# A change to a kernel

A Trainium2 kernel in raw Bass. Each change is traced through the code before it is run; then its result is given, and at the end why.

## The inputs

From the reference program:

~~~python
D_MODEL = 1024
BATCH = 1
SEQ = 256
DEPTH = 1
CHUNK = 64
N_MEM = 256
EPS = 1e-6
NEG_INF = -1e30
N_NORMS = 6
BRANCH_DIM = D_MODEL // 2
N_BRANCH = 3
HEAD_DIM = 64
A_Q_HEADS = BRANCH_DIM // HEAD_DIM
A_KV_HEADS = 2
A_GROUP = A_Q_HEADS // A_KV_HEADS
A_Q_DIM = A_Q_HEADS * HEAD_DIM
A_KV_DIM = A_KV_HEADS * HEAD_DIM
WINDOW = 128
WINDOW_CHUNKS = WINDOW // CHUNK
ATT_BLOCK = 128
SGU_CHUNK = 128
SGU_GROUPS = 4
SGU_DIM = BRANCH_DIM
SGU_GROUP_DIM = SGU_DIM // SGU_GROUPS
POOL_WINDOWS = (2, 4, 8, 16)
POOL_GROUPS = 4
POOL_DIM = BRANCH_DIM
POOL_GROUP_DIM = POOL_DIM // POOL_GROUPS
IN_SIZES = (A_Q_DIM, A_KV_DIM, A_KV_DIM, SGU_DIM, SGU_DIM, POOL_DIM, N_BRANCH * D_MODEL)
IN_DIM = A_Q_DIM + 2 * A_KV_DIM + 2 * SGU_DIM + POOL_DIM + N_BRANCH * D_MODEL
MEM_HEADS = 4
MEM_HEAD_DIM = 128
MEM_DIM = MEM_HEADS * MEM_HEAD_DIM
D_FF = 4 * D_MODEL
DEPTH_2 = 2
N_A = DEPTH_2 // 2
N_B = DEPTH_2 - N_A
N_HEADS = D_MODEL // HEAD_DIM
N_META = 16
BLOCK = 128
CONV_WIDTH = 3
def setup_inputs(seed=0):
    out = dict(first_inputs(seed))
    for name, value in second_inputs(seed + 1).items():
        if name != "x":
            out[name + "_2"] = value
    return out
def setup_inputs(seed=0):
    import zlib
    import numpy as np
    out = dict(_drawn_inputs(seed))
    spreads = {}
    factors = {'attn_sinks': 8.0,
     'norm_mix_g_2': 5.196,
     'norm_ffn_g_2': 4.959,
     'ffn_conv_b_2': 8.0,
     'rw_w1_2': 8.0,
     'rw_w2_2': 8.0,
     'rw_a0_2': 4.356,
     'rw_a1_2': 4.645,
     'rw_a2_2': 4.725,
     'rw_lnx_g_2': 64.0,
     'rw_lnx_b_2': 64.0,
     'kv_norm_g_2': 26.658,
     'final_norm_g_2': 8.082}
    for name, (base, spread) in spreads.items():
        noise = np.random.default_rng([zlib.crc32(name.encode()), seed]).standard_normal(out[name].shape)
        drawn = base * np.exp(spread * noise) if base else spread * noise
        out[name] = __import__('jax').numpy.asarray(drawn.astype(out[name].dtype))
    for name, factor in factors.items():
        out[name] = (out[name] * factor).astype(out[name].dtype)
    return out
~~~

## The kernel

This version passes the check below. Parts that the changes do not touch are left out, as marked.

~~~python
from contextlib import ExitStack
from dataclasses import dataclass
import numpy as np
import concourse.bass as bass
from concourse import mybir
ALU = mybir.AluOpType
ACT = mybir.ActivationFunctionType
F32 = mybir.dt.float32
AX_X = mybir.AxisListType.X
P = 128
D = 1024
KT = D // P
S = 256
META = 16
# ... lines 15 to 21 left out
N_QKV, N_SU, N_SV, N_PC, N_GATE = 6, 4, 4, 4, 24
# ... lines 23 to 91 left out
class Chain:
    def __init__(self, eng, sem):
        self.eng, self.sem, self.n, self.loop = eng, sem, 0, None
    def __call__(self, ins):
        ins.then_inc(self.sem, 1)
        self.n += 1
        self.eng.wait_ge(self.sem, self.n if self.loop is None else self.loop * self.per + self.n)
    def enter(self, index, per):
        self.loop, self.per, self.base = index, per, self.n
# ... lines 101 to 110 left out
    def wait(self, eng, name, it=None):
# ... lines 112 to 119 left out
    def wait(self, eng, name, n=1):
# ... lines 121 to 168 left out
def program(nc, stream, x_t, mem_t, meta_t, cols_d, consts_d, sinks_d, ws_t, b_sp, w_pool,
            w1_d, a1_d, g1_d, w2_d, a2_d, g2_d, out_t):
    with ExitStack() as ctx:
        def sem(name):
            return ctx.enter_context(nc.semaphore(name))
        ring = ctx.enter_context(nc.sbuf_tensor("ring", [P, RING, BLK], F32))
        consts = ctx.enter_context(nc.sbuf_tensor("consts", [P, N_CONSTS], F32))
        cols = ctx.enter_context(nc.sbuf_tensor("cols", [P, N_COLS], F32))
        res = ctx.enter_context(nc.sbuf_tensor("res", [P, KT, L], F32))
        small = ctx.enter_context(nc.sbuf_tensor("small", [P, 64], F32))
        rs = ctx.enter_context(nc.sbuf_tensor("rs", [P, L], F32))
        width = (212863 // 4) - (RING * BLK + N_CONSTS + N_COLS + KT * L + 64 + L) - 16
        width -= width % 8
        arena = ctx.enter_context(nc.sbuf_tensor("arena", [P, width], F32))
        ps = ctx.enter_context(nc.psum_tensor("ps", [P, 8, 512], F32))
        def const(name, rows=P):
            a, b = CONST_AT[name]
            return consts[0:rows, a:b]
        def col(name, k, rows=P):
            return cols[0:rows, COLS[name] + k:COLS[name] + k + 1]
        def col_wide(name, k, n, t):
            a = COLS[name] + k
            return cols[:, a:a + n].unsqueeze(2).to_broadcast([P, n, t])
        def over(a, n):
            return a.unsqueeze(1).to_broadcast([P, n, a.shape[1]])
        ident = const("ident")
# ... lines 195 to 201 left out
        qkv = one.take(N_QKV, S)
        su, sv = one.take(4, S), one.take(4, S)
# ... lines 204 to 206 left out
        sc1, sc0 = one.take(8, 2 * P), one.take(8, P)
# ... lines 208 to 215 left out
        memn = one.take(KT, S)
# ... lines 217 to 219 left out
        y1 = arena[:, one.at:one.at + KT * S].rearrange("p (a b) -> p a b", a=KT)
        win_a, win_b = one.take(4, L), one.take(4, L)
# ... lines 222 to 232 left out
        tmp = one.take(4, S)
# ... lines 234 to 244 left out
        ld_c, ld_m, ld_s = sem("ld_consts"), sem("ld_mem"), sem("ld_small")
# ... lines 246 to 248 left out
        act_chain, dve_chain, pool_chain = sem("act_chain"), sem("dve_chain"), sem("pool_chain")
        init_done = sem("init_done")
        x_scaled, mem_added = sem("x_scaled"), sem("mem_squares_added")
        ld_cols, ld_rest = sem("ld_cols"), sem("ld_rest")
# ... lines 253 to 255 left out
        sqd, summed, rooted, normed = sem("squared"), sem("summed"), sem("rooted"), sem("normed")
        at_s, at_m, at_p, at_n = sem("at_scores"), sem("at_max"), sem("at_exp"), sem("at_norm")
        at_t, at_tc = sem("at_turned"), sem("at_turned_copied")
        gates_up = sem("gates_up")
# ... lines 260 to 271 left out
        halves, normed0, up_sq = sem("half_blocks_used"), sem("mem_normed"), sem("up_squared")
# ... lines 273 to 294 left out
        ARM_PAIRS, GATES = 6, 12
        IN_PAIRS = ARM_PAIRS + GATES
# ... lines 297 to 523 left out
        def second_sync(sp):
            for i in range(4):
                sp.wait_ge(final, i + 1)
                sp.dma_start(out_t[:, 2 * i:2 * i + 2, :], hf[:, 2 * i:2 * i + 2, META:L]).then_inc(stored, 16)
            sp.wait_ge(stored, 16 * 4)
        def second_tensor(pe, mm, tiles, total):
            def squares_at(i):
                if i < 3:
                    pe.wait_ge(sq_part, i + 1)
                else:
                    pe.wait_ge(sqd, 4)
# ... lines 535 to 552 left out
            pe.wait_ge(rooted, 9)
# ... lines 554 to 601 left out
            seven_products(pe, mm, "rw_k", lambda: pe.wait_ge(ev["lora"], GB + 16))
# ... lines 603 to 665 left out
            def total_of(i, bank):
# ... lines 667 to 670 left out
                mm(gps(bank, L - at.start), const("mean"), sqb[:, 7, at], False, True).then_inc(summed, 1)
            def ffn(name, i, before):
# ... lines 673 to 675 left out
                for m in range(F2):
                    if m in CHAINED:
                        if m == 3:
                            pe.wait_ge(rooted, 10 + i)
# ... lines 680 to 698 left out
                seven_products(pe, mm, down, lambda: pe.wait_ge(ev[up], GB + 2 * F2))
# ... lines 700 to 709 left out
            seven_products(pe, mm, "sb_q", lambda: pe.wait_ge(ev["sb_k"], GB + 8))
# ... lines 711 to 720 left out
        def seven_products(pe, mm, name, second=None, only=None, within=None):
# ... lines 722 to 772 left out
        def keep_first_product(act, name, i):
            y = SEVEN[name]
            act.wait_ge(products, 3 * y.pair(i) + (3 if y.place[2][0] == y.place[1][0] and not y.chained else 1))
            if y.taken(i) > 0:
                act.wait_ge(ev[name], y.taken(i))
            nc.scalar.copy(QUADS[name][y.turn(i)][:, 0, 0:y.t], product_at(y, i, 1)).then_inc(p1_kept, 1)
# ... lines 779 to 806 left out
        def x_sums(link, tt, name, at=slice(None), scaled=False, count=True):
# ... lines 808 to 815 left out
        def seven_vector(dve, tt, name, quads, then=None, ready=1):
# ... lines 817 to 826 left out
        def chunk_tensor(pe, mm, value):
# ... lines 828 to 948 left out
            def centre_a(i):
                if i == 0:
                    pe.wait_ge(o_copied, NC - 1)
                mm(ps[:, BANK_A[i], 0:2 * TA], const("centre"), r_y[:, 2 * i:2 * i + 2, PART_A]).then_inc(y_pe.sem, 1)
# ... lines 953 to 1059 left out
            mm(ps[:, 0, :], const("centre"), r_y[:, :, PART_B]).then_inc(y_pe.sem, 1)
# ... lines 1061 to 1067 left out
        def value_tile(pe, mm, j, k0=0, k1=KT):
# ... lines 1069 to 1134 left out
        def second_scalar(act, link, f, root):
            cp = nc.scalar.copy
            for i in range(4):
                act.wait_ge(res_up, i + 1)
                f(xm[0][:, 2 * i:2 * i + 2, :], res[:, 2 * i:2 * i + 2, :], ACT.Square).then_inc(
# ... lines 1140 to 1169 left out
            for i in range(4):
                if i == 3:
                    nc.scalar.preload_act_table_set("natural_log_exp_and_others")
                    act.wait_ge(decays_summed, 1)
                    f(ep, cum, ACT.Exp).then_inc(decays_up, 1)
                    f(en, cum, ACT.Exp, scale=-1.0).then_inc(decays_up, 1)
                    f(epre, epre, ACT.Exp).then_inc(decays_up, 1)
# ... lines 1177 to 1217 left out
        def residual_scalar(act, f, name, gain, seven):
            for j in range(KT):
# ... lines 1220 to 1223 left out
                f(sqb[:, j, at], res[:, j, at], ACT.Square).then_inc(res_sq, 1)
                f(hf[:, j, at], res[:, j, at], ACT.Copy, scale=col(gain[0], gain[1] + j)).then_inc(res_scaled, 1)
        def ffn_scalar(act, f, root, name, layer, which):
# ... lines 1227 to 1231 left out
            for m in range(F2):
# ... lines 1233 to 1235 left out
                for s in (2 * m, 2 * m + 1):
                    act.wait_ge(ev[name + "_up"], GB + s + 1)
                    act.wait_ge(ffm, m0 + m + 1)
                    f(cu[:, s % 4, :], uu[:, s % 4, :], ACT.Identity, scale=cols[:, wc + s:wc + s + 1],
                      bias=cols[:, bc + s:bc + s + 1]).then_inc(ffc, 1)
# ... lines 1241 to 1246 left out
        def chunk_scalar(act, link, last_value):
# ... lines 1248 to 1285 left out
            def squared_a(i):
                y_pe.wait(act, "centred_a", i + 1)
                f(y_sq[:, 2 * i:2 * i + 2, PART_A], ps[:, BANK_A[i], 0:2 * TA].rearrange("p (n t) -> p n t", n=2),
                  ACT.Square).then_inc(y_act.sem, 1)
            def inverse(name, bank, part, t):
                y_pe.wait(act, "sum_" + name)
                link(f(s16a[:, part], ps[:, bank, 0:t], ACT.Ln, bias=gn_eps_c, scale=1.0 / 64))
                f(s16a[:, part], s16a[:, part], ACT.Exp, scale=-0.5).then_inc(y_act.sem, 1)
# ... lines 1294 to 1342 left out
            f(y_sq[:, :, PART_B], ps[:, 0, :].rearrange("p (n t) -> p n t", n=KT), ACT.Square).then_inc(y_act.sem, 1)
            inverse("b", 4, PART_B, TB)
        def stick_scalar(act, f, t):
            if t < KT:
# ... lines 1347 to 1352 left out
                f(e, e, ACT.Exp, scale=-1.0).then_inc(k_soft, 1)
                act.wait_ge(k_soft, 3 * t + 2)
                f(e, e, ACT.Ln, bias=one_c).then_inc(k_soft, 1)
            if 1 <= t <= KT:
                act.wait_ge(k_arg, t)
                f(ee[(t - 1) % 3], zs[(t - 1) % 2], ACT.Exp).then_inc(k_w, 1)
        def second_vector(dve, link, v, tt, stt, ts, inverse_root, take):
# ... lines 1360 to 1466 left out
            def gate(name, src, part, ns):
# ... lines 1468 to 1495 left out
            def quads_to_res(name, i, which, queries=False):
# ... lines 1497 to 1502 left out
                def add_squares(j):
                    dve.wait_ge(res_sq, 8 * which + j)
# ... lines 1505 to 1533 left out
            def quads_scaled(name, i, dst):
# ... lines 1535 to 1547 left out
                tt(dst, dst, over(rs[:, at], 2), ALU.mult).then_inc(ev[name], 2)
# ... lines 1549 to 1578 left out
            for j in range(2):
                dve.wait_ge(used, FIRST["sb_k"] + j + 1)
                tt(kT[:, j, :], gps(4 + j), rs[:, 0:L], ALU.mult).then_inc(ev["sb_k"], 1)
# ... lines 1582 to 1604 left out
            for i in range(4):
                part = hf[:, 2 * i:2 * i + 2, META:L]
                tt(part, part, over(rs[:, META - K0:L2], 2), ALU.mult).then_inc(final, 1)
        def ffn_vector(dve, link, tt, stt, name, layer, quads_chained):
# ... lines 1609 to 1614 left out
            for m in range(F2):
                if m in CHAINED:
                    quads_chained(up, m, uu[:, (2 * m) % 4:(2 * m) % 4 + 2, :])
                else:
                    for s in (2 * m, 2 * m + 1):
                        dve.wait_ge(used, b + s + 1)
                        tt(uu[:, s % 4, :], gps(3 + 4 * (s % 2), width), rs[:, 0:width], ALU.mult).then_inc(ev[up], 1)
# ... lines 1622 to 1649 left out
        def chunk_vector(dve, link, v, tt, cpv, gate_a, bonus):
            def blocks(bank):
                return ps[:, bank, :].rearrange("p (q j) -> p q j", q=KT)
            ident = over(const("ident64"), KT)
            def blocks_of_row(x):
                return x.rearrange("p (q j) -> p q j", q=KT)
            def grams(c):
                for hq in range(2):
                    dve.wait_ge(gram_ready, 2 * c + hq + 1)
                    for p in range(2):
                        tt(gram[c][:, 4 * hq:4 * hq + 4, p, :],
                           ps[:, 4 + 2 * hq + p, :].rearrange("p (q j) -> p q j", q=4),
                           over(const("causal" if c else "causal0"), 4), ALU.mult).then_inc(gram_masked, 1)
            def first(c):
# ... lines 1664 to 1670 left out
                tt(blocks_of_row(tmt[c]), blocks_of_row(tmt[c]), ident, ALU.add).then_inc(first_inverse, 1)
# ... lines 1672 to 1769 left out
        def stick_vector(dve, t, tt, stt, ts, cpv):
            b, c, e = t % 2, (t - 1) % 2, ee[t % 3]
            if t < KT:
# ... lines 1773 to 1776 left out
                stt(out=zs[b], in0=z, scalar=0.125, in1=over(stick_mask, 2), op0=ALU.mult,
# ... lines 1778 to 1783 left out
            if t < KT:
                dve.wait_ge(used, value_block(t) + 1)
                tt(vT[:, t, :], ps[:, 3 - t % 2, 0:L], rs[:, 0:L], ALU.mult).then_inc(ev["sb_v"], 1)
# ... lines 1787 to 1793 left out
            if t < KT:
                dve.wait_ge(k_soft, 3 * t + 3)
                dve.wait_ge(k_l1, t + 1)
                stt(out=ll[b], in0=ll[b], scalar=-1.0, in1=e, op0=ALU.mult, op1=ALU.subtract).then_inc(k_l, 1)
        block = ctx.enter_context(nc.Block())
        @block.sync
        def _(sp):
# ... lines 1801 to 1817 left out
            def in_pairs(name):
                y = SEVEN[name]
                per = len(y.groups)
                for i in range(4):
                    for g in range(per):
                        for r in range(2):
                            b = y.block(i, g) + r
                            sp.wait_ge(used, b - RING + 1)
                            sp.dma_start(ring[:, b % RING, :], stream[y.first + per * (2 * i + r) + g]
# ... lines 1827 to 1844 left out
        def _(pe):
            def mm(out, lhs, rhs, start=True, stop=True):
                return nc.tensor.matmul(out, lhs, rhs, start=start, stop=stop)
# ... lines 1848 to 1871 left out
            def slice_done(part, whole, which, k):
                if k in (0, 2, 4):
                    pe.wait_ge(part, 3 * which[0] + k // 2 + 1)
                elif k == 6:
                    pe.wait_ge(whole, which[1])
            def total(bank, src, n, t, which, matrix="mean", squares=None):
                for k in range(n):
                    if squares:
                        slice_done(sq_part, sqd, squares, k)
                    last = mm(ps[:, bank, 0:t], const(matrix), src[:, k, :], k == 0, k == n - 1)
                last.then_inc(summed, 1)
            pe.wait_ge(init_done, 1)
            for _ in range(5):
                mm(ps[:, 0, 0:S], qkv[:, 5, 0:P], qkv[:, 5, :])
            pe.sem_inc(ev["qfirst"], GB)
            pe.sem_inc(ev["qkvs"], GB)
            tiles("qfirst", FIRST["in"], 1, hu, S, bank0=4, norm=lambda k: pe.wait_ge(x_scaled, k // 2 + 1))
            tiles("qfirst", FIRST["in"] + 1, 1, hu, S, j0=1, bank0=4)
            arms_dve.wait(pe, "x_added")
            pe.wait_ge(ld_c, 16)
            total(0, sq, 2, S, "in")
# ... lines 1893 to 1928 stand in the diff
            pe.wait_ge(rooted, 3)
            pe.wait_ge(at_tc, 1)
            for c in range(2):
                for e in range(8):
                    last = nc.tensor.transpose(ps[:, 4 + 2 * c + e // 4, (e % 4) * P:(e % 4 + 1) * P],
                                               sc1[:, e, c * P:(c + 1) * P], ident)
            last.then_inc(at_t, 1)
            pe.wait_ge(ev["gate"], 2 * IN_PAIRS)
            arms_dve.wait(pe, "sgu_normed")
            for c in range(2):
                for g in range(4):
                    last = nc.tensor.transpose(ps[:, c, g * P:(g + 1) * P], sv[:, g, c * P:(c + 1) * P], ident)
            last.then_inc(arms_pe.sem, 1)
            pe.wait_ge(pl_w, 1)
            pe.wait_ge(ld_s, 16 * 5)
            for g in range(4):
                last = mm(ps[:, 2 + g // 2, (g % 2) * S:(g % 2 + 1) * S], wpl[:, g, :], pcp[:, g, META:L])
            last.then_inc(arms_pe.sem, 1)
            pe.wait_ge(at_tc, 2)
            pe.wait_ge(at_n, 2)
            for e in range(8):
                last = nc.tensor.transpose(ps[:, 4 + e // 4, (e % 4) * P:(e % 4 + 1) * P], sc0[:, e, :], ident)
            last.then_inc(at_t, 1)
            arms_dve.wait(pe, "sgu_turned_copied")
            pe.wait_ge(init_done, 2)
# ... lines 1954 to 1957 left out
            def values(c, k, probs, first, last):
                for kv in range(2):
                    r = slice(64 * kv, 64 * kv + 64)
                    ins = mm(ps[r, 6 + c, :], vtok[:, k, r], probs[:, 4 * kv:4 * kv + 4, :], first, last)
# ... lines 1962 to 1968 left out
            pe.wait_ge(gates_up, IN_PAIRS)
# ... lines 1970 to 1991 left out
            pe.wait_ge(normed0, 1)
            pe.sem_inc(ev["mem_k"], GB)
            tiles("mem_k", FIRST["mem_kv"], 1, memn, S, bank0=4)
            tail_dve.wait(pe, "out_added")
            mm(ps[:, 0, 0:S], const("mean"), sq[:, 0, :], True, False)
            tail_act.wait(pe, "out", 15)
            mm(ps[:, 0, 0:S], const("mean"), sq[:, 7, :], False, True).then_inc(summed, 1)
            tiles("mem_k", FIRST["mem_kv"] + 1, 3, memn, S, j0=1, bank0=4)
            pe.wait_ge(ev["out"], GB + 8)
            pe.wait_ge(rooted, 4)
            for j in range(4):
# ... lines 2003 to 2009 left out
                if j == 1:
                    pe.wait_ge(ev["mem_k"], GB + 1)
                    tail_dve.wait(pe, "hm_added")
                    mm(ps[:, 4, 0:S], const("mean"), sq[:, 0, :], True, False)
                    mm(ps[:, 4, 0:S], const("mean"), sq[:, 1, :], False, True).then_inc(summed, 1)
            def mem_values(j):
                b = FIRST["mem_kv"] + 4 + j
                arrived(pe, b)
                for c in range(2):
                    for k in range(KT):
                        last = mm(ps[:, c, j * P:(j + 1) * P], memn[:, k, c * P:(c + 1) * P],
# ... lines 2021 to 2025 left out
            pe.wait_ge(rooted, 5)
# ... lines 2027 to 2034 left out
            for c in range(2):
                pe.wait_ge(mm_n, c + 1)
                for m in range(2):
                    for e in range(4):
                        last = nc.tensor.transpose(ps[:, 2 + 4 * c + m, e * P:(e + 1) * P],
                                                   msc[:, 4 * c + e, m * P:(m + 1) * P], ident)
# ... lines 2041 to 2064 left out
            def total_ym(hh):
                tail_dve.wait(pe, ("ym_added0", "ym_added1")[hh])
                for k in range(4):
                    last = mm(ps[:, 6 + hh, 0:P], const("mean"), sq[:, k, HALVES[hh]], k == 0, k == 3)
# ... lines 2069 to 2094 left out
            def total_hf():
                pe.wait_ge(rooted, 7)
                tail_dve.wait(pe, "hf_added")
                mm(ps[:, 7, 0:S], const("mean"), sq[:, 0, :], True, False)
                mm(ps[:, 7, 0:S], const("mean"), sq[:, 1, :], False, True).then_inc(tail_pe.sem, 1)
# ... lines 2100 to 2104 left out
            seven_products(pe, mm, "upq", fourth)
            pe.wait_ge(ev["upq"], FF - UH - 2)
            def total_yf(tiles_of):
                for k in tiles_of:
# ... lines 2109 to 2112 left out
                    else:
                        pe.wait_ge(sqd, 3)
                    last = mm(ps[:, 6, 0:S], const("mean"), sq[:, k, :], k == 0, k == KT - 1)
                return last
            for i in range(4):
                seven_products(pe, mm, "down", lambda: pe.wait_ge(ev["upq"], FF - UH), only=i,
                               within=(lambda: total_yf(range(2))) if i == 3 else None)
            total_yf(range(6, 8)).then_inc(summed, 1)
            for _ in range(8):
                mm(ps[:, 7, L:512], const("ones"), consts[:, 0:512 - L])
            second_tensor(pe, mm, tiles, total)
        @block.scalar
        def _(act):
            link = Chain(act, act_chain)
            f = nc.scalar.activation
            def root(bank, at, scale=1.0, which=0):
                act.wait_ge(summed, which)
                link(f(rs[:, at], ps[:, bank, 0:at.stop - at.start], ACT.Ln, bias=eps_c, scale=scale))
                f(rs[:, at], rs[:, at], ACT.Exp, scale=-0.5).then_inc(rooted, 1)
# ... lines 2132 to 2135 left out
            for i in range(4):
                act.wait_ge(ld_x[i], 16)
                f(sq[:, 2 * i:2 * i + 2, :], merged[:, 2 * i:2 * i + 2, :], ACT.Square).then_inc(tail_act.sem, 1)
            act.wait_ge(init_done, 1)
            root(0, slice(0, S), which=1)
            act.dma_start(memn, mem_t).then_inc(ld_m, 16)
            act.dma_start(consts[:, 3 * P:], consts_d[:, 3 * P:N_CONSTS]).then_inc(ld_rest, 16)
            act.dma_start(xr, x_t).then_inc(ld_rest, 16)
            for dst, src in ((sink_sb, sinks_d), (wst, ws_t), (wpl, w_pool), (bsp, b_sp.to_broadcast([P, 512])),
                             (res[:, :, 0:META], meta_t)):
                act.dma_start(dst, src).then_inc(ld_s, 16)
            b = FIRST["in"]
            for j in range(4, 6):
                act.wait_ge(used, b + j + 1)
                f(qkv[:, j, :], ps[:, j % GB, 0:S], ACT.Copy).then_inc(ev["qkvs"], 1)
            def gate_up(i):
                act.wait_ge(ev["gate"], 2 * (i + 1))
                if i < 4:
                    dst, func = (su, sv)[i // 2][:, i % 2 * 2:i % 2 * 2 + 2, :], ACT.Gelu_apprx_tanh
                elif i < ARM_PAIRS:
                    dst, func = pcp[:, i % 2 * 2:i % 2 * 2 + 2, META:L], ACT.Copy
                else:
# ... lines 2158 to 2188 stand in the diff
            act.wait_ge(at_t, 2)
            for c in range(2):
                for q in range(2):
                    last = nc.scalar.copy(pt1[:, c, 4 * q:4 * q + 4, :], ps[:, 4 + 2 * c + q, :])
            last.then_inc(at_tc, 1)
            arms_pe.wait(act, "pool_out")
            for g in range(4):
                last = f(yc[:, g, :], ps[:, 2 + g // 2, (g % 2) * S:(g % 2 + 1) * S], ACT.Copy,
                         scale=col("pool_scale", g))
            last.then_inc(pl_y, 1)
            act.wait_ge(at_t, 3)
            for q in range(2):
                last = nc.scalar.copy(pt0[:, 4 * q:4 * q + 4, :], ps[:, 4 + q, :])
            last.then_inc(at_tc, 1)
            def squares_of_y(j0, j1):
                for j in range(j0, j1):
                    if j % 2 == 0:
                        keep_first_product(act, "down", j // 2)
                    act.wait_ge(ev["down"], j + 1)
                    f(sq[:, j, :], y1[:, j, :], ACT.Square).then_inc(y1_sq if j < 7 else sqd, 1)
            def scaled_y(j0, j1):
                for j in range(j0, j1):
                    last = f(y1[:, j, :], y1[:, j, :], ACT.Copy, scale=col("g_norm", 40 + j))
                last.then_inc(yg_done, 1)
            def square(dst, src):
                f(dst, src, ACT.Square).then_inc(tail_act.sem, 1)
            for j in range(KT):
                act.wait_ge(ev["out"], GB + j + 1)
                square(sq[:, j, :], y1[:, j, :])
                tail_act.wait(act, "out", 2 * j + 1)
                f(y1[:, j, :], y1[:, j, :], ACT.Copy, scale=col("g_norm", 8 + j)).then_inc(tail_act.sem, 1)
# ... lines 2220 to 2224 left out
            root(0, slice(0, S), which=4)
            for i in range(4):
                tail_dve.wait(act, "res_out", i + 1)
                for k in (2 * i, 2 * i + 1):
                    f(h[:, k, :], xr[:, k, :], ACT.Copy, scale=col("g_norm", 16 + k)).then_inc(tail_act.sem, 1)
# ... lines 2230 to 2232 left out
            root(4, slice(0, S), which=5)
            for e in range(8):
                act.wait_ge(mm_m, e // 4 + 1)
                ins = f(msc[:, e, :], ps[:, 4 + e // 2, (e % 2) * 256:(e % 2) * 256 + 256], ACT.Exp,
                        bias=small[:, 16 + e:17 + e], scale=128 ** -0.5, accum_out=small[:, 24 + e:25 + e])
# ... lines 2238 to 2245 left out
            def square_ym(hh, g):
                tail_dve.wait(act, *(("ym_taken01", 1), ("ym_taken01", 2), ("ym_taken2", 1), ("ym_taken3", 1))[2 * hh + g])
                square(sq[:, 4 * g:4 * g + 4, HALVES[hh]], y1[:, 4 * g:4 * g + 4, HALVES[hh]])
            def scale_ym(hh):
                tail_act.wait(act, *(("ym_sq0", 2), ("ym_sq1", 1))[hh])
                for j in range(KT):
                    last = f(y1[:, j, HALVES[hh]], y1[:, j, HALVES[hh]], ACT.Copy, scale=col("g_norm", 24 + j))
                last.then_inc(tail_act.sem, 1)
            def root_ym(hh):
                root(6 + hh, HALVES[hh], which=6 + hh)
            def scaled_hf(hh):
                for k in range(KT):
                    tail_dve.wait(act, ("res_ym0", "res_ym1")[hh], k // 4 + 1)
                    f(h[:, k, HALVES[hh]], xr[:, k, HALVES[hh]], ACT.Copy,
                      scale=col("g_norm", 32 + k)).then_inc(tail_act.sem, 1)
# ... lines 2261 to 2274 left out
            for s in range(UH):
                act.wait_ge(used, b + s + 1)
                act.wait_ge(up_sq, s + 1)
                f(tmp[:, s % 4, :], ps[:, s, 0:S], ACT.Relu).then_inc(ev["up"], 1)
            act.wait_ge(up_sq, GB + UH)
            for i in range(UH // 2, FF // 2):
                keep_first_product(act, "upq", i)
                if i == UH // 2 + 1:
                    tail_pe.wait(act, "hf_summed")
                    link(f(rs2, ps[:, 7, 0:S], ACT.Ln, bias=eps_c))
                    f(rs2, rs2, ACT.Exp, scale=-1.0).then_inc(tail_act.sem, 1)
# ... lines 2286 to 2289 left out
            root(6, slice(0, S), which=8)
            act.wait_ge(sqd, 3)
            act.wait_ge(y1_sq, 7)
            scaled_y(6, 8)
            second_scalar(act, link, f, root)
        @block.vector
        def _(dve):
            link = Chain(dve, dve_chain)
            v = nc.vector
            tt, stt, ts = v.tensor_tensor, v.scalar_tensor_tensor, v.tensor_scalar
            def inverse_root(which):
                dve.wait_ge(rooted, which)
            def residual_yf():
                inverse_root(8)
                for i in range(4):
                    c = slice(2 * i, 2 * i + 2)
                    dve.wait_ge(yg_done, 1 + i // 3)
                    link(tt(y1[:, c, :], y1[:, c, :], over(rs[:, 0:S], 2), ALU.mult))
                    tt(xr[:, c, :], xr[:, c, :], y1[:, c, :], ALU.add).then_inc(res_up, 1)
            v.memset(qkv[:, 5, :], 1.0)
            v.memset(small[:, 0:1], EPS)
            v.memset(small[:, 1:2], GN_EPS)
            v.memset(small[:, 2:3], 1.0).then_inc(init_done, 1)
            dve.wait_ge(ld_gains, 16)
            for i in range(4):
                c = slice(2 * i, 2 * i + 2)
                dve.wait_ge(ld_x[i], 16)
                tt(hu[:, c, :], merged[:, c, :], col_wide("g_norm", 2 * i, 2, S), ALU.mult).then_inc(x_scaled, 1)
# ... lines 2318 to 2325 left out
            inverse_root(1)
            dve.wait_ge(x_scaled, 4)
            for i in range(4):
                c = slice(2 * i, 2 * i + 2)
                tt(h[:, c, :], hu[:, c, :], over(rs[:, 0:S], 2), ALU.mult).then_inc(norm_part if i < 3 else normed, 1)
            dve.wait_ge(norm_part, 3)
            dve.wait_ge(normed, 1)
            x_sums(link, tt, "gate")
            weight_sums(dve, tt, "gate", 0, 0)
            for j in range(4):
                dve.wait_ge(used, FIRST["in"] + j + 1)
                tt(qkv[:, j, :], ps[:, 4 + j, 0:S], rs[:, 0:S], ALU.mult).then_inc(ev["qfirst"], 1)
            weight_sums(dve, tt, "gate", 1, 0)
            def gate_quads(i):
                y = SEVEN["gate"]
                q = QUADS["gate"][i % 2]
                p1, u2, uv, quarters = q[:, 0, :], q[:, 1, :], q[:, 2:4, :], q[:, 4:8, :]
                two = lambda p: product_at(y, i, p, 2).rearrange("p (a t) -> p a t", a=2)
                dve.wait_ge(used, y.block(i + 1))
                dve.wait_ge(p1_kept, y.pair(i) + 1)
                link(tt(u2, p1, product_at(y, i, 6), ALU.add))
                if i >= 2:
                    dve.wait_ge(gates_up, i - 1)
                tt(quarters[:, 2, :], p1, product_at(y, i, 2), ALU.add)
                link(tt(uv, two(7), over(u2, 2), ALU.add))
                tt(quarters[:, 0:4:3, :], uv, two(4), ALU.add)
                tt(quarters[:, 1, :], uv[:, 0, :], product_at(y, i, 5), ALU.add).then_inc(ev["gate"], 2)
                if i + 2 < IN_PAIRS:
                    weight_sums(dve, tt, "gate", i + 2, 0)
            dve.wait_ge(ld_s, 16 * 5)
            v.memset(wst[64:P, :, 0:64], 0.0)
            link(v.memset(pcp[:, :, 0:META], 0.0))
            gate_quads(0)
            gate_quads(1)
# ... lines 2360 to 2411 stand in the diff
            v.tensor_copy(svt[:, 1, :], ps[:, 1, :]).then_inc(arms_dve.sem, 1)
            for c in range(2):
                part = yb[:, :, c * P:(c + 1) * P]
                arms_pe.wait(dve, "sgu_out", c + 1)
                link(tt(part, ps[:, c, :].rearrange("p (a b) -> p a b", a=4),
                        bsp.rearrange("p (a b) -> p a b", a=4), ALU.add))
                ins = tt(part, part, su[:, :, c * P:(c + 1) * P], ALU.mult)
            ins.then_inc(arms_dve.sem, 1)
            for at, c in enumerate((1, 0)):
                arms_pe.wait(dve, "att_out", at + 1)
                v.tensor_copy(ya[:, :, c * P:(c + 1) * P],
                              ps[:, 6 + c, :].rearrange("p (a b) -> p a b", a=4)).then_inc(arms_dve.sem, 1)
            for at, u in enumerate(ARMS):
                n, br = u // 3, u % 3
                if at % 6 in (2, 5):
                    dve.wait_ge(used, FIRST["branch"] + 3 * (at // 6) + (1 if at % 6 == 2 else 3))
                else:
# ... lines 2429 to 2432 left out
                else:
                    tt(tmp[:, br, :], g, src, ALU.mult).then_inc(ev["branch"], 1)
                    dve.wait_ge(ev["branch"], GB + at + 1)
                    ins = tt(merged[:, n, :], merged[:, n, :], tmp[:, br, :], ALU.add)
# ... lines 2437 to 2440 left out
            def take(name, b, n, dst, t, per=1):
                for j in range(n):
                    dve.wait_ge(used, b + per * (j + 1))
                    v.tensor_copy(dst[:, j, :], ps[:, j % GB, 0:t]).then_inc(ev[name], 1)
            for j in range(KT):
                dve.wait_ge(used, FIRST["out"] + j + 1)
                v.tensor_copy(y1[:, j, :], ps[:, j % GB, 0:S]).then_inc(ev["out"], 1)
# ... lines 2448 to 2455 left out
            inverse_root(4)
            for i in range(4):
                c = slice(2 * i, 2 * i + 2)
                link(tt(y1[:, c, :], y1[:, c, :], over(rs[:, 0:S], 2), ALU.mult))
                tt(xr[:, c, :], xr[:, c, :], y1[:, c, :], ALU.add).then_inc(tail_dve.sem, 1)
# ... lines 2461 to 2464 left out
            inverse_root(5)
            for j in range(4):
                tail_pe.wait(dve, "queries", j + 1)
                tt(qm[:, j, :], ps[:, j, 0:S], rs[:, 0:S], ALU.mult).then_inc(ev["mem_q"], 1)
            for c in range(2):
                dve.wait_ge(mm_s, c + 1)
                for q in (2 * c, 2 * c + 1):
                    link(v.tensor_reduce(small[:, 16 + 2 * q:18 + 2 * q],
                                         ps[:, 4 + q, :].rearrange("p (a b) -> p a b", a=2), AX_X, ALU.max))
                m = small[:, 16 + 4 * c:20 + 4 * c]
                ts(m, m, -(128 ** -0.5), None, ALU.mult).then_inc(mm_m, 1)
            for c in range(2):
                dve.wait_ge(mm_p, 4 * c + 4)
                tot = small[:, 24 + 4 * c:28 + 4 * c]
                link(v.reciprocal(tot, tot))
                part = msc[:, 4 * c:4 * c + 4, :]
                tt(part, part, tot.unsqueeze(2).to_broadcast([P, 4, 2 * P]), ALU.mult).then_inc(mm_n, 1)
# ... lines 2482 to 2488 left out
            def take_ym(hh, g):
# ... lines 2490 to 2493 left out
                v.tensor_copy(y1[:, 4 * g:4 * g + 4, HALVES[hh]], ps[:, (2 if hh else 6) + g, :].rearrange(
# ... lines 2495 to 2499 left out
            def residual_ym(hh):
                r = rs[:, HALVES[hh]]
                tail_act.wait(dve, ("ym_scaled0", "ym_scaled1")[hh])
                dve.wait_ge(rooted, 6 + hh)
                for g in range(2):
                    x, y = xr[:, 4 * g:4 * g + 4, HALVES[hh]], y1[:, 4 * g:4 * g + 4, HALVES[hh]]
                    link(tt(y, y, over(r, 4), ALU.mult))
# ... lines 2507 to 2522 left out
            for s in range(UH):
                dve.wait_ge(ev["up"], GB + s + 1)
                tt(act_up[:, s, :], tmp[:, s % 4, :], tmp[:, s % 4, :], ALU.mult).then_inc(up_sq, 1)
            def quads_squared(i):
# ... lines 2527 to 2539 left out
                stt(out=dst, in0=quarters, scalar=0.0, in1=quarters, op0=ALU.max, op1=ALU.mult).then_inc(up_sq, 1)
# ... lines 2541 to 2544 left out
            def quads_to_y(i):
# ... lines 2546 to 2560 left out
                tt(y1[:, 2 * i, :], y1[:, 2 * i, :], rs2, ALU.mult).then_inc(ev[name], 1)
# ... lines 2562 to 2565 left out
                tt(y1[:, 2 * i + 1, :], y1[:, 2 * i + 1, :], rs2, ALU.mult).then_inc(ev[name], 1)
# ... lines 2567 to 2574 left out
        def _(pool):
            link = Chain(pool, pool_chain)
            g = nc.gpsimd
            pool.wait_ge(sqd, 1)
# ... lines 2579 to 2584 left out
            pool.wait_ge(gates_up, ARM_PAIRS)
            pool.wait_ge(init_done, 2)
            pool.wait_ge(ld_rest, 32)
# ... lines 2588 to 2673 left out
    ins = {
        "stream": stream, "x_t": feature_tiles(a["x"][0]), "mem_t": feature_tiles(a["mem"][0]),
        "meta_t": feature_tiles(a["meta_tokens_2"]), "cols": np.ascontiguousarray(cols),
        "consts": CONSTS, "sinks": np.tile(a["attn_sinks"], (P, 1)),
        "ws_t": np.ascontiguousarray(a["w_spatial"][0].transpose(2, 0, 1)),
        "b_sp": a["b_spatial"][0].reshape(1, 512),
# ... lines 2680 to 2691 left out
~~~

## The check

Each version is built for the chip and then run in the instruction-level simulator with its race detector on. The run must end, and the outputs must be finite and agree with the reference within bounds. A version can fail by a data race, a semaphore race, a deadlock, NaN or inf, wrong values, a read of memory that it has not written, or a refusal by the build. The simulator fills memory that was never written with NaN and refuses most reads of bytes that still belong to an earlier tile. The race detector takes semaphore waits and drains, with what follows from them, as order. Queue order serves between TensorE's matmuls and transposes, except in the row-tile case below; on another engine it does not order a compute instruction's write after an earlier compute instruction's read, whatever the distance. It also counts as data races, when nothing orders them, two engines on one PSUM bank and 32-partition quadrant, reads included; two matmuls from different row tiles of one tiling mode into one bank and quadrant; and two Pool instructions in which different Q7 cores both read or both write the same 16 partitions, the cores being counted from each operand's start partition. A wait on an engine's compute instruction covers its earlier compute instructions. Most reads of SBUF or PSUM bytes last written under another tensor's name are refused, padding included.

## Change 1, to the kernel above

~~~diff
--- before.py
+++ after.py
@@ -1893,36 +1893,34 @@
             tiles("qfirst", FIRST["in"] + 2, 2, hu, S, j0=2, bank0=4)
             pe.wait_ge(rooted, 1)
             tiles("qkvs", FIRST["in"] + 4, 2, h, S, norm=(0, 1))
-            for i in range(ARM_PAIRS):
+            for i in range(IN_PAIRS):
                 if i == 1:
                     pe.wait_ge(ev["qkvs"], GB + 2)
-                if i == 4:
+                if i == 2:
                     pe.wait_ge(ev["qfirst"], GB + 4)
                     pe.wait_ge(mem_added, 1)
                     pe.wait_ge(ld_rest, 32)
                     mm(ps[:, 4, 0:S], const("mean"), y1[:, 0, :]).then_inc(summed, 1)
-                seven_products(pe, mm, "gate", only=i)
-            pe.wait_ge(rooted, 2)
-            for t in range(4):
-                for kv in range(2):
-                    r = slice(64 * kv, 64 * kv + 64)
-                    last = mm(ps[:, 4 + 2 * kv + t // 2, (t % 2) * 256:(t % 2) * 256 + 256],
-                              qkv[r, t, P:S], qkv[r, 4, :])
-            last.then_inc(at_s, 1)
-            for i in range(ARM_PAIRS, ARM_PAIRS + 4):
-                seven_products(pe, mm, "gate", only=i)
-            pe.wait_ge(at_m, 1)
-            for t in range(4):
-                for kv in range(2):
-                    r = slice(64 * kv, 64 * kv + 64)
-                    last = mm(ps[:, 4 + kv, t * P:(t + 1) * P], qkv[r, t, 0:P], qkv[r, 4, 0:P])
-            last.then_inc(at_s, 1)
-            pe.wait_ge(sqd, 2)
-            total(6, tmp, 4, S, "sgu")
-            for c in range(2):
-                last = nc.tensor.transpose(ps[:, 7, c * P:(c + 1) * P], qkv[:, 5, c * P:(c + 1) * P], ident)
-            last.then_inc(at_t, 1)
-            for i in range(ARM_PAIRS + 4, IN_PAIRS):
+                if i == 3:
+                    pe.wait_ge(rooted, 2)
+                    for t in range(4):
+                        for kv in range(2):
+                            r = slice(64 * kv, 64 * kv + 64)
+                            last = mm(ps[:, 4 + 2 * kv + t // 2, (t % 2) * 256:(t % 2) * 256 + 256],
+                                      qkv[r, t, P:S], qkv[r, 4, :])
+                    last.then_inc(at_s, 1)
+                if i == 7:
+                    pe.wait_ge(at_m, 1)
+                    for t in range(4):
+                        for kv in range(2):
+                            r = slice(64 * kv, 64 * kv + 64)
+                            last = mm(ps[:, 4 + kv, t * P:(t + 1) * P], qkv[r, t, 0:P], qkv[r, 4, 0:P])
+                    last.then_inc(at_s, 1)
+                    pe.wait_ge(sqd, 2)
+                    total(6, tmp, 4, S, "sgu")
+                    for c in range(2):
+                        last = nc.tensor.transpose(ps[:, 7, c * P:(c + 1) * P], qkv[:, 5, c * P:(c + 1) * P], ident)
+                    last.then_inc(at_t, 1)
                 seven_products(pe, mm, "gate", only=i)
             pe.wait_ge(at_n, 1)
             pe.wait_ge(at_m, 2)
@@ -2158,31 +2156,27 @@
                     dst, func = gates[:, 2 * (i - ARM_PAIRS):2 * (i - ARM_PAIRS) + 2, :], ACT.Sigmoid
                 f(dst.rearrange("p a (b t) -> p a b t", b=2),
                   QUADS["gate"][i % 2][:, 4:8, :].rearrange("p (a b) t -> p a b t", a=2), func).then_inc(gates_up, 1)
-            for i in range(ARM_PAIRS + 4):
+            act.wait_ge(ld_m, 16)
+            f(y1, memn, ACT.Square).then_inc(sqd, 1)
+            def weights_of_scores(r):
+                sc, m, n = (sc1, sc0)[r], 16 + 24 * r, 24 + 24 * r
+                act.wait_ge(at_m, r + 1)
+                for e in range(8):
+                    link(f(sc[:, e, :], sc[:, e, :], ACT.Exp, bias=small[:, m + e:m + 1 + e],
+                           accum_out=small[:, n + e:n + 1 + e]))
+                f(small[:, n + 8:n + 16], small[:, n + 8:n + 16], ACT.Exp).then_inc(at_p, 1)
+            for i in range(IN_PAIRS):
+                if i == 2:
+                    gate_up(1)
+                    root(4, slice(0, S), which=2)
                 keep_first_product(act, "gate", i)
-                if i > 0:
+                if i > 0 and i != 2:
                     gate_up(i - 1)
-                if i == 1:
-                    act.wait_ge(ld_m, 16)
-                    f(y1, memn, ACT.Square).then_inc(sqd, 1)
-                if i == 4:
-                    root(4, slice(0, S), which=2)
-            act.wait_ge(at_m, 1)
-            for e in range(8):
-                link(f(sc1[:, e, :], sc1[:, e, :], ACT.Exp, bias=small[:, 16 + e:17 + e],
-                       accum_out=small[:, 24 + e:25 + e]))
-            f(small[:, 32:40], small[:, 32:40], ACT.Exp).then_inc(at_p, 1)
-            keep_first_product(act, "gate", ARM_PAIRS + 4)
-            gate_up(ARM_PAIRS + 3)
-            act.wait_ge(at_m, 2)
-            for e in range(8):
-                link(f(sc0[:, e, :], sc0[:, e, :], ACT.Exp, bias=small[:, 40 + e:41 + e],
-                       accum_out=small[:, 48 + e:49 + e]))
-            f(small[:, 56:64], small[:, 56:64], ACT.Exp).then_inc(at_p, 1)
-            root(6, slice(0, S), scale=2.0, which=3)
-            for i in range(ARM_PAIRS + 5, IN_PAIRS):
-                keep_first_product(act, "gate", i)
-                gate_up(i - 1)
+                if i == 5:
+                    weights_of_scores(0)
+                if i == 7:
+                    weights_of_scores(1)
+                    root(6, slice(0, S), scale=2.0, which=3)
             gate_up(IN_PAIRS - 1)
             nc.scalar.preload_act_table_set("natural_log_exp_and_others")
             act.wait_ge(ld_rest, 32)
@@ -2360,52 +2354,54 @@
             dve.wait_ge(ld_m, 16)
             dve.wait_ge(sqd, 1)
             link(tt(memn, memn, col_wide("g_mem", 0, KT, S), ALU.mult))
-            gate_quads(2)
-            gate_quads(3)
-            inverse_root(2)
-            tt(memn, memn, over(rs[:, 0:S], KT), ALU.mult).then_inc(normed0, 1)
-            v.memset(win_a[:, :, 0:META], 0.0)
-            v.memset(win_b[:, :, 0:META], 0.0).then_inc(init_done, 1)
-            gate_quads(4)
-            gate_quads(5)
-            dve.wait_ge(ld_rest, 32)
-            for r in range(2):
-                nk, sc, mask = (2 * P, sc1, "att1") if r == 0 else (P, sc0, "att0")
-                m = small[:, 16 + 24 * r:24 + 24 * r]
-                ex = small[:, 32 + 24 * r:40 + 24 * r]
+            def masked_scores(r):
+                nk, sc, mask = ((2 * P, sc1, "att1"), (P, sc0, "att0"))[r]
                 dve.wait_ge(at_s, r + 1)
                 per = 512 // nk
                 for q in range(8 // per):
-                    ins = stt(out=sc[:, per * q:per * q + per, :],
-                              in0=ps[:, 4 + q, :].rearrange("p (a b) -> p a b", a=per), scalar=0.125,
-                              in1=over(const(mask), per), op0=ALU.mult, op1=ALU.add)
-                    link(ins)
+                    link(stt(out=sc[:, per * q:per * q + per, :],
+                             in0=ps[:, 4 + q, :].rearrange("p (a b) -> p a b", a=per), scalar=0.125,
+                             in1=over(const(mask), per), op0=ALU.mult, op1=ALU.add))
+            def largest_scores(r):
+                sc, m, ex = (sc1, sc0)[r], small[:, 16 + 24 * r:24 + 24 * r], small[:, 32 + 24 * r:40 + 24 * r]
                 link(v.tensor_reduce(m, sc, AX_X, ALU.max))
                 link(tt(m, m, sink_sb, ALU.max))
                 link(tt(ex, sink_sb, m, ALU.subtract))
                 ts(m, m, -1.0, None, ALU.mult).then_inc(at_m, 1)
-                if r == 0:
-                    for i in range(ARM_PAIRS, ARM_PAIRS + 2):
-                        gate_quads(i)
-                    dve.wait_ge(gates_up, 4)
-                    tt(tmp, sv, sv, ALU.mult).then_inc(sqd, 1)
-                    link(tt(sv, sv, col_wide("g_sgu", 0, 4, S), ALU.mult))
-                    for i in range(ARM_PAIRS + 2, ARM_PAIRS + 4):
-                        gate_quads(i)
+            def normed_scores(r):
+                nk, sc = ((2 * P, sc1), (P, sc0))[r]
+                tot = small[:, 24 + 24 * r:32 + 24 * r]
+                dve.wait_ge(at_p, r + 1)
+                link(tt(tot, tot, small[:, 32 + 24 * r:40 + 24 * r], ALU.add))
+                link(v.reciprocal(tot, tot))
+                tt(sc, sc, tot.unsqueeze(2).to_broadcast([P, 8, nk]), ALU.mult).then_inc(at_n, 1)
+            gate_quads(2)
+            dve.wait_ge(ld_rest, 32)
+            masked_scores(0)
+            inverse_root(2)
+            v.memset(win_a[:, :, 0:META], 0.0)
+            v.memset(win_b[:, :, 0:META], 0.0).then_inc(init_done, 1)
+            gate_quads(3)
+            largest_scores(0)
+            gate_quads(4)
+            dve.wait_ge(gates_up, 4)
+            tt(tmp, sv, sv, ALU.mult).then_inc(sqd, 1)
+            link(tt(sv, sv, col_wide("g_sgu", 0, 4, S), ALU.mult))
+            gate_quads(5)
+            tt(memn, memn, over(rs[:, 0:S], KT), ALU.mult).then_inc(normed0, 1)
+            gate_quads(6)
+            masked_scores(1)
+            largest_scores(1)
             dve.wait_ge(at_t, 1)
             v.tensor_copy(vtok, ps[:, 7, 0:S].rearrange("p (a b) -> p a b", a=2)).then_inc(at_tc, 1)
-            for r in range(2):
-                nk, sc = (2 * P, sc1) if r == 0 else (P, sc0)
-                tot = small[:, 24 + 24 * r:32 + 24 * r]
-                ex = small[:, 32 + 24 * r:40 + 24 * r]
-                dve.wait_ge(at_p, r + 1)
-                link(tt(tot, tot, ex, ALU.add))
-                link(v.reciprocal(tot, tot))
-                tt(sc, sc, tot.unsqueeze(2).to_broadcast([P, 8, nk]), ALU.mult).then_inc(at_n, 1)
-                gate_quads(ARM_PAIRS + 4 + r)
+            gate_quads(7)
+            normed_scores(0)
+            gate_quads(8)
+            normed_scores(1)
+            gate_quads(9)
             inverse_root(3)
             tt(sv, sv, over(rs[:, 0:S], 4), ALU.mult).then_inc(arms_dve.sem, 1)
-            for i in range(ARM_PAIRS + 6, IN_PAIRS):
+            for i in range(10, IN_PAIRS):
                 gate_quads(i)
             arms_pe.wait(dve, "sgu_turned")
             v.tensor_copy(svt[:, 0, :], ps[:, 0, :])
~~~

### Trace

1. Hunks in order.
- PE: the gate loop now runs i = 0..11. The mean of `y1` into bank 4 moves from i=4 to i=2. The first scores (banks 4-7, `at_s` 1) move to just before pair 3. The second scores (banks 4, 5), `total(6, tmp, …)` and the transposes into bank 7 move to just before pair 7.
- ACT: the square of `memn` into `y1` (`sqd` 1) moves ahead of the loop. `root(4)` moves before `keep_first_product` of pair 2. Both exponentials become `weights_of_scores(r)`, at i=5 and i=7, with `root(6)` after the second.
- DVE: three helpers replace the loops over r. Masking, maxima, `tmp`, `memn*rs`, `vtok` and the normalisations are interleaved with `gate_quads(2)`..`gate_quads(9)`. The `win_a`/`win_b` memsets stay after `inverse_root(2)`.

2. Is `y1` safe to write earlier, and to overwrite with the memsets? `y1` begins at `one.at`, where `win_a, win_b` are then taken: 2048 floats against 8·272 = 2176, so they overlap. ACT's Square waits `ld_m` 16 and follows ACT's waits on `used` through block 6 of "in", so the q/k/v products are complete. Pool waits `sqd` 1 and adds the squares, `mem_added` 1 goes to PE, PE's matmul gives `summed` 2, and ACT's root gives `rooted` 2. DVE waits `inverse_root(2)` before the memsets. Every access to the squares is therefore behind them. Pool's body at 2579-2584 is left out; its printed start waits only `sqd` 1.

3. Does the early bank 4 matmul meet a reader? PE waits `ev["qfirst"]` GB+4, so DVE has read banks 4-7. At i=3 PE waits `rooted` 2, so ACT's `Ln` read of bank 4 has ended before the scores overwrite it. `qkv[:, 4]` and `qkv[:, 5]` come from ACT and are covered by the `ev["qkvs"]` GB+2 wait at i=1. `qkv[:, 0:4]` are covered by `qfirst`.

4. Do gate products use banks 4-7? `product_at` is left out. In the earlier version scores lay in banks 4-7 across pairs 6 onward, and were written after pair 5 without waiting for its evacuation, so neither parity can occupy those banks. The products stay in banks 0-3.

5. Row tiles in the scores: kv=0 uses rows 0-63 and writes banks 4, 5; kv=1 uses rows 64-127 and writes banks 6, 7. In the second set kv=1 writes bank 5, which kv=0 wrote earlier. `at_m` 1 stands between, and it is incremented after `masked_scores(0)` has read all four banks through linked instructions. Within each set the two row tiles have different banks. Bank 6 (total) and bank 7 (transposes) were also read by that mask, so the PSUM bank rule of the Trainium skill is kept. `masked_scores(1)` reads banks 4 and 5 only (per = 4, q = 0, 1), ACT reads 6, and DVE later reads 7 after `at_t` 1.

6. ACT trips by hand. i=0: keep 0. i=1: keep 1, up 0. i=2: up 1, root, keep 2. i=3: keep 3, up 2. i=4: keep 4, up 3. i=5: keep 5, up 4, weights(0). i=6: keep 6, up 5. i=7: keep 7, up 6, weights(1), root(6). i=11: keep 11, up 10; then up 11. Each `gate_up` occurs exactly once and in order, so `gates_up` reaches 12.

7. Is there a cycle around pair 2? `gate_up(1)` needs `ev["gate"]` 4, from `gate_quads(1)`, which needs `p1_kept` 2, given at i=1. Then `root(4)` needs `summed` 2. PE issues that before pair 2's products and waits `mem_added`, which needs only `sqd` 1 from before ACT's loop. So ACT reaches keep 2. DVE's `gate_quads(2)` needs `p1_kept` 3 and `gates_up` 1, both available. It closes.

8. A cycle around pairs 3-6? DVE waits `at_s` 1 after `gate_quads(2)`. PE gives it after pair 2 and `rooted` 2, with no need of pair 3. `gate_quads(3)` needs `gates_up` 2 and keep 3; pair 3's weight sums came in `gate_quads(1)`. `largest_scores(0)` gives `at_m` 1. `gate_quads(4)` needs keep 4 and `gates_up` 3 (up 2 at i=3). DVE's wait `gates_up` 4 is up 3 at i=4, which needs `gate_quads(3)`: done. `gate_quads(5)` needs keep 5, before weights(0). `gate_quads(6)` needs keep 6, after weights(0), whose `at_m` 1 is already set; its sums came from `gate_quads(4)`.

9. Pair 7: PE waits `at_m` 1 and `sqd` 2, both issued by DVE before `gate_quads(5)`, so `at_s` 2, `summed` 3 and `at_t` 1 follow. DVE does `masked_scores(1)`, gives `at_m` 2 and copies `vtok`, with no need of pair 7. ACT at i=7 waits keep 7, `gate_quads(6)`, `at_m` 2 and `summed` 3: all attainable. `gate_quads(7)` needs keep 7 and `gates_up` 6 (i=6). `gate_quads(8)` needs keep 8, after root(6). `normed_scores(1)` needs `at_p` 2 from i=7. `gate_quads(11)` needs `gates_up` 10, up 9 at i=10. No wait looks forward.

10. Could `root(6)` overwrite `rs` before `memn*rs` has read it? `summed` 3 rests on `sqd` 2, which DVE increments before that multiply, so it alone would not do. But ACT first runs `weights_of_scores(1)`, which waits `at_m` 2. `largest_scores(1)` follows the `memn` multiply on DVE, and a wait on an engine's compute instruction covers its earlier compute ones. The order holds. Likewise `root(4)`'s overwrite of the first `rs` follows `qfirst` GB+4 through PE and `summed`.

11. `small` ranges: r=0 has m 16:24, totals 24:32, extra 32:40; r=1 has 40:48, 48:56, 56:64. ACT's n = 24 + 24r gives `n + 8:n + 16` = 32:40 and 56:64. These match the DVE helpers. The exponentials are linked, and the last one's `at_p` covers them. `reciprocal` and the sum are linked before use.

12. Same-engine hazards on DVE: every stt of a mask is linked before the reduction, and the maximum and `ex` are linked before `m` is negated. The pair `tt(tmp, sv, sv)` then `tt(sv, sv, …)` has no wait between its read and its write, but both lines and their adjacency are exactly those of the version that passed, so the change adds no new access there. `memn`'s first product is linked before its second.

13. Uninitialised reads: "att1" and "att0" are behind `ld_rest` 32 on DVE, `sink_sb` behind `ld_s` 80, and `ident` behind PE's `ld_c` 16. `sv` is complete at `gates_up` 4. `memn` is finished before `normed0`, on which PE waits later. After the loop PE waits `at_n` 1, `at_m` 2, `rooted` 3 and `at_tc` 1 before reusing banks 4-7.

14. Any remaining doubt lies in left-out allocations, where an alias of `sc1` or `y1` could matter; nothing printed shows one. Arithmetic is unchanged. The riskiest new access is `root(6)` writing `rs` near the delayed `memn*rs`, closed by `act.wait_ge(at_m, r + 1)` with r = 1. The forecast is a pass.

Verdict before the run: it passes the check (chance of passing: 85 in 100).

### Result

The version passed the check. It also gave the right result on a Trainium2 chip.

## Why change 1 passed

A near version failed with a data race:

~~~text
RaceCondition: Single-core race (core 0)
WRITE(arena) without proper synchronization with prior op READ(arena) which is Pool instruction #7, but this WRITE is only synchronized with Pool instructions through #4.
Prior Instruction I-13853 :  PL TensorTensor wait:S[pool_chain]>=1 out=[dt.float32@arena_set+29504:[[38696, 128], [1, 512]]] in=[dt.float32@arena_set+29504:[[38696, 128], [1, 512]], dt.float32@arena_set+30016:[[38696, 128], [1, 512]]] op=AluOpType.add  update:S[pool_chain]++1
Current Instruction I-10076 : DVE Memset wait:S[dve_chain]>=10 out=[dt.float32@arena_set+29504:[[38696, 128], [272, 4], [1, 16]]] mode=Const constant=0 
~~~

From that version to this one:

~~~diff
--- before.py
+++ after.py
@@ -2355,6 +2355,4 @@
             dve.wait_ge(sqd, 1)
             link(tt(memn, memn, col_wide("g_mem", 0, KT, S), ALU.mult))
-            v.memset(win_a[:, :, 0:META], 0.0)
-            v.memset(win_b[:, :, 0:META], 0.0).then_inc(init_done, 1)
             def masked_scores(r):
                 nk, sc, mask = ((2 * P, sc1, "att1"), (P, sc0, "att0"))[r]
@@ -2381,4 +2379,7 @@
             dve.wait_ge(ld_rest, 32)
             masked_scores(0)
+            inverse_root(2)
+            v.memset(win_a[:, :, 0:META], 0.0)
+            v.memset(win_b[:, :, 0:META], 0.0).then_inc(init_done, 1)
             gate_quads(3)
             largest_scores(0)
@@ -2388,5 +2389,4 @@
             link(tt(sv, sv, col_wide("g_sgu", 0, 4, S), ALU.mult))
             gate_quads(5)
-            inverse_root(2)
             tt(memn, memn, over(rs[:, 0:S], KT), ALU.mult).then_inc(normed0, 1)
             gate_quads(6)
~~~

`y1` is a view at `one.at`, and `win_a, win_b = one.take(4, L), one.take(4, L)` are then taken from the same place. The squares fill 8·256 = 2048 floats and the windows 2·4·272 = 2176, so each memset of 16 leading columns falls on bytes of the squares; those of `win_a` lie in the 1024 floats that the Pool add in the message reads.

The change keeps `inverse_root(2)` ahead of `v.memset(win_a[:, :, 0:META], 0.0)`. That wait, like the `at_s` 1 wait in `masked_scores(0)` just before it, which PE gives only after its own wait on `rooted` 2, carries the order: `mem_added` 1 to PE, PE's mean of `y1` to `summed` 2, ACT's `root(4, …, which=2)` to `rooted` 2, then DVE. It covers both Pool's adds and PE's read.

The near version had the memsets straight after `memn`'s first multiply, behind only `dve.wait_ge(sqd, 1)`, which says that ACT has written the squares, not that Pool has used them. Its message shows this: a DVE Memset of pattern `[272, 4], [1, 16]` at `arena_set+29504`, likely `win_a`, against Pool's in-place add of 512 elements at the same offset. The memset was synchronized with Pool only through #4, while the read was #7. The rule is the check's: two engines sharing bytes, at least one of them writing, need order between them from waits or drains. The Trainium skill's overview also calls unsynchronised concurrent access a real hazard.

The trace in hindsight. The forecast was right. Step 2 decided it: it found the overlap, 2048 against 2176 floats, and closed it with `inverse_root(2)`, a wait that stood only after the memsets in the near version. Step 14 ranks `root(6)` on `rs` as riskiest; that access is closed by `at_m` 2, as step 10 says, but the near run shows the memsets were the tighter place.

Steps 1 and 6 miscount the loop: `ARM_PAIRS, GATES = 6, 12` makes `IN_PAIRS` 18, so it runs i = 0..17 and `gates_up` reaches 18, not 12. Step 9 accordingly stops at `gate_quads(11)`, but pairs 12 to 17 repeat the same pattern of waits, so the verdict stands. Step 4 rests on inference, since `product_at` is left out, and step 2 on Pool's unprinted body. Step 12 closes the `sv` read and rewrite only on adjacency in the earlier version. The pass settles these three for the simulator; the chip run shows a right result only. The near version on a chip: not run.

To carry over. When work is reordered in a kernel whose buffers overlap in one arena, check that each early write waits for the last reader of the overlapped bytes, here through `rooted` 2, and not merely for their producer, here `sqd` 1.
